# A change to a kernel

A Trainium2 kernel in Tile. Each change is traced through the code before it is run; then its result is given, and at the end why.

## The inputs

From the reference program:

~~~python
D_MODEL = 1024
BATCH = 1
SEQ = 1024
DEPTH = 1
DEC_BATCH = 8
DEC_SEQ = 4
PAST_LEN = 8192
PAGE_SIZE = 128
A_WIDTH = D_MODEL // 2
A_GROUPS = 4
A_GROUP_DIM = A_WIDTH // A_GROUPS
CHUNK = 128
B_HEADS = 8
HEAD_DIM = 64
B_WIDTH = B_HEADS * HEAD_DIM
KV_HEADS = 2
GQA = B_HEADS // KV_HEADS
BLOCK = 64
N_SELECT = 16
WINDOW = 512
CMP_HIDDEN = HEAD_DIM
N_KV_SLOTS = 6
N_PAGED_SLOTS = 4
QBLOCK = 128
D_FF = ((8 * D_MODEL // 3) + 127) // 128 * 128
CONV_W = 3
EPS = 1e-6
NEG = -1e30
FORCE_SCORE = 1e4
PAD_POS = -(2 ** 30)
KV_COLS = N_KV_SLOTS * KV_HEADS * HEAD_DIM
IN_COLS = 2 * A_WIDTH + B_WIDTH + KV_COLS + 3 * B_HEADS + 2 * D_MODEL
SPLIT_IDX = (2 * A_WIDTH, 2 * A_WIDTH + B_WIDTH, 2 * A_WIDTH + B_WIDTH + KV_COLS,
             2 * A_WIDTH + B_WIDTH + KV_COLS + 3 * B_HEADS)
kernel_name = "hybrid_gmlp_nsa_convffn_adaln_step"
~~~

The reference program's inputs, by name, type and shape:

~~~text
x_prompt: float32 [1, 1024, 1024]
x_sample: float32 [8, 4, 1024]
cache_kv: float32 [1, 640, 128, 4, 2, 64]
state_kv_win: float32 [1, 8, 512, 2, 2, 64]
state_ffn_conv: float32 [1, 8, 2, 5632]
page_table: int32 [8, 64]
c_prompt: float32 [1, 1024]
c_sample: float32 [8, 1024]
w_ada: float32 [1, 1024, 6144]
b_ada: float32 [1, 6144]
g_norm1: float32 [1, 1024]
w_in: float32 [1, 1024, 4376]
ln_v_g: float32 [1, 512]
ln_v_b: float32 [1, 512]
w_spatial: float32 [1, 4, 128, 128]
b_spatial: float32 [1, 4, 128]
cmp_pe: float32 [1, 2, 64, 64]
cmp_w1: float32 [1, 2, 64, 64, 64]
cmp_b1: float32 [1, 2, 64]
cmp_w2: float32 [1, 2, 64, 64]
cmp_b2: float32 [1, 2, 64]
w_branch_a: float32 [1, 512, 1024]
w_branch_b: float32 [1, 512, 1024]
w_out: float32 [1, 1024, 1024]
g_norm2: float32 [1, 1024]
w_up: float32 [1, 1024, 5632]
w_conv: float32 [1, 3, 5632]
b_conv: float32 [1, 5632]
w_down: float32 [1, 2816, 1024]
g_final: float32 [1024]
~~~

## The kernel

This version passes the check below. Parts that the changes do not touch are left out, as marked.

~~~python
from contextlib import ExitStack
import concourse.bass as bass
import concourse.tile as tile
from concourse import mybir
F32 = mybir.dt.float32
F32R = mybir.dt.float32r
BF = mybir.dt.bfloat16
I32 = mybir.dt.int32
AF = mybir.ActivationFunctionType
OP = mybir.AluOpType
AX = mybir.AxisListType
PSUM = bass.MemoryType.PSUM
R = 1056
NP = 1024
CH = ((0, 384), (384, 768), (768, 1056))
HR, HB = 528, 264
HQ = 304
# ... lines 18 to 20 left out
US = 2265
S2, S3 = 4, 2
EARLY = 8
TILES = (4, 5, 1, 6, 0, 7, 2, 3)
# ... lines 25 to 29 left out
class TP:
# ... lines 31 to 33 left out
    def __call__(self, shape, dt=F32, tag=None, bufs=None):
        TP.count += 1
        kw = {"name": f"t{TP.count}"}
        if tag is not None:
            kw["tag"] = tag
            kw["bufs"] = bufs
        return self.pool.tile(shape, dt, **kw)
    def release(self):
        self.pool.release()
def step_kernel(tc, A):
# ... lines 44 to 53 left out
    def behind(ins):
        queue = ExitStack()
        for i in ins:
            queue.enter_context(tc.issue_after(i.ins))
        return queue
    def new_pool(name, side=None):
        kw = {} if side is None else {"side": side}
        return TP(tc.alloc_tile_pool(name=name, bufs=1, reuse_waits="tile", **kw))
    dram = TP(tc.alloc_tile_pool(name="dram", bufs=1, space=bass.MemoryType.DRAM))
    def psum_pool(n):
        return TP(tc.alloc_tile_pool(name=f"psum{n}", bufs=1, reuse_waits="tile", space=PSUM))
    psum = psum_pool(0)
    def pA():
        return psum([128, 512], F32, "A", 4)
# ... lines 68 to 75 left out
    C = new_pool("consts")
    C2 = new_pool("consts2", "right")
    S = new_pool("slots")
    NS = 24
    def slot(dt=F32):
        return S([128, R], dt, "S", NS)
    ident = C([128, 128])
    pool.memset(ident, 1.0)
    pool.affine_select(out=ident, in_=ident, pattern=[[-1, 128]], compare_op=OP.is_equal,
                       fill=0.0, base=0, channel_multiplier=1)
    identb = C2([128, 128], BF)
# ... lines 87 to 89 left out
    maskb = C2([128, 256], BF)
    pool.memset(maskb, 0.0)
    pool.affine_select(out=maskb[:, 0:128], in_=maskb[:, 0:128], pattern=[[1, 128]],
                       compare_op=OP.is_gt, fill=NEG, base=0, channel_multiplier=-1)
    pool.affine_select(out=maskb[:, 128:256], in_=maskb[:, 128:256], pattern=[[-1, 128]],
                       compare_op=OP.is_ge, fill=NEG, base=0, channel_multiplier=1)
    rep = C2([128, 128])
    pool.memset(rep, 0.0)
    for kk in range(-3, 4):
        pool.affine_select(out=rep, in_=rep, pattern=[[-1, 128]], compare_op=OP.not_equal,
                           fill=1.0, base=32 * kk, channel_multiplier=1)
    cg4 = C2([128, 4])
# ... lines 102 to 104 left out
    cmp01 = C2([128, 8, 16], BF)
    pool.memset(cmp01, 1.0)
    pool.affine_select(out=cmp01, in_=cmp01, pattern=[[128, 8], [-64, 16]], compare_op=OP.is_ge,
                       fill=0.0, base=1 - 64, channel_multiplier=1)
    cmpadd = C2([128, 8, 16], BF)
    dve.tensor_scalar(cmpadd, cmp01, -1.0, -NEG, op0=OP.add, op1=OP.mult)
    tmpi = new_pool("ints", "right")
    pi = tmpi([128, 1], I32)
    pool.iota(pi, pattern=[[0, 1]], base=0, channel_multiplier=1)
    ci = tmpi([128, 128], I32)
    pool.iota(ci, pattern=[[1, 128]], base=0, channel_multiplier=0)
# ... lines 116 to 130 left out
    grp = C2([128, 128])
# ... lines 132 to 134 left out
    new_win = C2([128, 2, 32], BF)
# ... lines 136 to 140 left out
    new_sel = C2([128, 8, 32], BF)
# ... lines 142 to 146 left out
    old_win = C2([128, 4])
# ... lines 148 to 153 left out
    bt_sel = C2([128, 2, 128])
# ... lines 155 to 158 left out
    head01 = C2([128, 8])
    c_raw = col(0, 127)
    dve.tensor_scalar(head01, c_raw[:, 0:8], p_head, None, op0=OP.is_equal)
    tri32 = C2([128, 32])
# ... lines 163 to 166 left out
    tmpi.release()
    W = new_pool("weights", "right")
    wq, RAWS = sync, 4
    R1 = new_pool("r1", "right")
    R0 = new_pool("r0")
    hblk = R1([32, 2, 64])
    pool.memset(hblk, 1.0)
    pool.affine_select(out=hblk, in_=hblk, pattern=[[-16, 2], [0, 64]], compare_op=OP.is_ge,
                       fill=0.0, base=0, channel_multiplier=1)
    pool.affine_select(out=hblk, in_=hblk, pattern=[[16, 2], [0, 64]], compare_op=OP.is_ge,
                       fill=0.0, base=15, channel_multiplier=-1)
    cT = R0([128, 8, 9])
    sync.dma_start(cT, A["cT"])
    X = R0([128, 8, R])
    xs = [X[:, k] for k in range(8)]
    def x_load(c):
        a, b = CH[c]
# ... lines 184 to 187 left out
    bada = C2([128, 48])
# ... lines 189 to 191 left out
    sc = C2([128, 8, 32])
# ... lines 193 to 198 left out
    WP = 524
    def ada_load(ch, raw, per, queue):
        tiles = []
        for p0 in range(0, 8, per):
            t = raw()
            queue.dma_start(t, A["w_ada"][ch][:, p0 * 512:(p0 + per) * 512])
            tiles.append(t)
        return tiles
    def ada_chunk(ch, tiles, per, own, bank, bank2):
        ps = bank()
        for h in range(2):
            for g in range(4):
                k = 4 * h + g
                mm(ps[32 * g:32 * g + 32], sc[:, k], tiles[k // per][:, (k % per) * 512:(k % per + 1) * 512],
                   h == 0, h == 1)
        modev = own()
        yield act.copy(modev, ps)
# ... lines 216 to 254 left out
    def newton_rsqrt(v, n):
# ... lines 256 to 261 left out
        roots.append(dve.scalar_tensor_tensor(y, t, 1.5, y, op0=OP.add, op1=OP.mult))
# ... lines 263 to 270 left out
    def split(t, hi, lo):
        act.copy(hi, t)
        dve.tensor_tensor(lo, t, hi.bitcast(F32), op=OP.subtract)
    RB = R0([128, R])
    def x_stats(c):
        a, b = CH[c]
# ... lines 277 to 284 left out
    def x_mult(c):
        a, b = CH[c]
        for k in range(8):
            (pool if k % 3 == 2 else dve).tensor_tensor(xs[k][:, a:b], xs[k][:, a:b], RB[:, a:b], op=OP.mult)
    def wload(src, n):
        raw = W([128, WP], F32, "raw", RAWS)[:, 0:n]
        wq.dma_start(raw, src)
        hi = W([128, WP], F32R, "hi", 4)[:, 0:n]
        lo = W([128, WP], F32R, "lo", 4)[:, 0:n]
        split(raw, hi, lo)
        return hi, lo
    def rows_weights(ch):
        return [wload(A["w_rows"][ch][:, p0 * 262:(p0 + 2) * 262], 524) for p0 in range(0, 8, 2)]
    half = lambda: slot()[:, 0:1024]
    early = {ch: ada_load(ch, half, 2, sync) for ch in (0, 2, 1, 3)}
    wr = rows_weights(2)
    x_stats(0)
    for n, ch in enumerate((0, 2, 1, 3)):
        if n < 2:
            x_stats(n + 1)
        for _ in ada_chunk(ch, early[ch], 2, lambda: slot()[:, 0:512], pU, pT):
            pass
        if n == 1:
            with behind(roots[-1:]):
                for c in range(3):
                    x_mult(c)
    ptab = C2([8, 64], I32)
    act.dma_start(ptab, A["pt"])
    dve.tensor_scalar(ptab, ptab, 0, 639, op0=OP.max, op1=OP.min)
    w1s = [slot() for _ in range(4)]
# ... lines 315 to 318 left out
    w2 = C2([128, 2, 64])
# ... lines 320 to 322 left out
    b1 = C2([128, 1])
    act.dma_start(b1, A["b1"])
    b2k = C2([128, 1])
    for h in range(2):
        act.dma_start(b2k[64 * h:64 * h + 64], A["b2"][0:64])
    b2v = C2([128, 2, 64])
# ... lines 329 to 332 left out
    hh = [slot(F32R) for _ in range(8)]
    hl = [slot(F32R) for _ in range(8)]
    def h_tile(k, a, b):
# ... lines 336 to 345 left out
        hi = act.copy(hh[k][:, a:b], t)
        return hi, (pool if k % 3 == 2 else dve).tensor_tensor(hl[k][:, a:b], t, hh[k][:, a:b].bitcast(F32),
                                                                 op=OP.subtract)
    def weights_t(src, K):
        hi, lo = [], []
        for p0 in range(0, K, 4):
            n = min(4, K - p0)
            a, b = wload(src[:, p0 * 128:(p0 + n) * 128], n * 128)
            for i in range(n):
                hi.append(a[:, i * 128:(i + 1) * 128])
                lo.append(b[:, i * 128:(i + 1) * 128])
        return hi, lo
    def products(w, xh, xl, a, b, evac, behind=(), bank=pA):
        ps = bank()[:, 0:b - a]
        K = len(xh)
        for k in reversed(range(K)):
            with ExitStack() as queue:
                for step, ins in behind:
                    if K - 1 - k >= step:
# ... lines 365 to 369 left out
    def dense(src, K, xh, xl, evac, load_weights=weights_t):
        w = load_weights(src, K)
        for a, b in CH:
# ... lines 373 to 376 left out
    G = C2([128, 9, 24])
    vs_new = C2([128, 256])
    dve.memset(vs_new, 0.0)
    def rows(ch, steps=[(tt, k) for tt in range(9) for k in range(8)]):
        hi, lo = [], []
        for a, b in wr:
            for i in range(2):
                hi.append(a[:, i * 262:(i + 1) * 262])
                lo.append(b[:, i * 262:(i + 1) * 262])
        banks = {}
        for tt, k in steps:
            n = 128 if tt < 8 else 32
            c0 = tt * 128
            x0 = min(c0, R - 128)
            if k == 0:
                banks[tt] = pA()[:, 0:262]
            ps = banks[tt]
            mm(ps, hh[k][:, x0:x0 + 128], hi[k], k == 0, False)
            mm(ps, hh[k][:, x0:x0 + 128], lo[k], False, False)
            mm(ps, hl[k][:, x0:x0 + 128], hi[k], False, k == 7)
# ... lines 397 to 410 left out
            pool.dma_start(A["o_rows"][ch - 2][c0:c0 + n], rk)
# ... lines 412 to 422 left out
    KC, VC = slot(), slot()
# ... lines 424 to 427 left out
    b1t = C2([128, 1])
    pages, starts, freed = ([], [], []), [], {}
    def load_pages(items, after=None, share=(1, 4, 6), depth=2):
        for n in range(0, len(items), 4):
            i = items[n][2]
# ... lines 433 to 437 left out
                return nc.values_load_multi_w_load_instructions(
                    ptab[i // 64:i // 64 + 1, i % 64:i % 64 + 4], engines=[kind],
                    min_val=0, max_val=639, skip_runtime_bounds_check_because="the table was clamped on chip")[1]
            with ExitStack() as order:
                if len(before) >= depth:
                    order.enter_context(tc.issue_after(before[-depth].ins))
                if own and after is not None:
                    order.enter_context(tc.issue_after(after.ins))
                rs = load()
            for (dst, src, _), r in zip(items[n:n + 4], rs):
# ... lines 448 to 453 stand in the diff
        b, half = n // 2, n % 2
# ... lines 455 to 461 stand in the diff
            compress_load(n)
        st, home = paged.pop(n)
        ps = pU()
        for d in range(32):
            for s in range(2):
                m = mm(ps[64 * s:64 * s + 64, 0:128], w1(d, s),
                       st[:, :, s * 128 + 4 * d:s * 128 + 4 * d + 4], d == 0, d == 31)
            if d == 0 and hidden:
# ... lines 470 to 476 stand in the diff
    def compress_end(m=None, bank=None):
        n, g = hidden.pop()
        b, half = n // 2, n % 2
        q0 = 64 * half
        pt = (bank or (pT if n >= 14 else pU))()
        with behind([m] if m else []):
            for h in range(2):
                mm(pt[64 * h:64 * h + 64, 0:64], w2[:, 0], g[:, h], True, True)
            for h in range(2):
                mm(pt[q0:q0 + 64, 64 + 64 * h:128 + 64 * h], g[:, h], w2[:, 1], True, True)
        with tc.high_priority() if n >= 14 else ExitStack():
            dve.tensor_scalar(kc_of(b)[:, 64 * half:64 * half + 64], pt[:, 0:64], b2k, None, op0=OP.add)
# ... lines 489 to 494 left out
    for c in range(3):
        with behind(last):
            for k in range(8):
                last = h_tile(k, *CH[c])
        rows(2, [(tt, k) for h in (range(4), range(4, 8)) for tt in range(3 * c, 3 * c + 3) for k in h])
    R0.release()
    PG = new_pool("pages")
    with behind(last):
# ... lines 503 to 505 left out
    first = compress(0)
    kcb = C2([128, 2, 16])
    dve.memset(kcb, 0.0)
    vcb = C2([128, 4, 128])
    dve.memset(vcb, 0.0)
    ps = pU()
# ... lines 512 to 531 left out
    compress_act(*first)
    compress_load(1)
    R1.release()
    RV = new_pool("rv", "right")
    RV2 = new_pool("rv2", "right")
# ... lines 537 to 544 left out
    pool.affine_select(out=wsp, in_=wsp, pattern=[[0, 4], [1, 128]], compare_op=OP.is_ge,
                       fill=0.0, base=0, channel_multiplier=-1)
# ... lines 547 to 557 left out
    def step(n):
        compress_act(*compress(n))
        if n < 15:
            compress_load(n + 1)
    rows(0)
    wr = rows_weights(1)
    step(1)
    rows(1)
    step(2)
# ... lines 567 to 570 left out
        st = RV2([128, 6], F32, "bn", 2)[0:n]
        dve.bn_stats(st, vn[tt])
        dve.bn_aggr(mv[0:n, tt], st)
    vv = C2([128, 9])
# ... lines 575 to 587 left out
    sig_d = dram([16, 128, R])
    stored = []
    ya_d = dram([4, 128, R])
    for j in range(4):
        u = slot()
        dense(A["w_t"][j], 8, hh, hl,
# ... lines 594 to 603 left out
                                  bsp[:, j, None, :].to_broadcast([128, 4, 128]), op=OP.add)
            else:
                mm(ps[:, 0:32], vn[8][:, 128 * j:128 * j + 128], wsps[:, j].rearrange("p b t -> p (b t)"), True, True)
                dve.tensor_tensor(tmp[:, 0:32].rearrange("p (b t) -> p b t", t=4),
                                  ps[:, 0:32].rearrange("p (b t) -> p b t", t=4),
                                  bsp[:, j, None, 0:4].to_broadcast([128, 8, 4]), op=OP.add)
            uc = u[:, 512 * s:512 * s + w]
            pool.tensor_tensor(uc, uc, tmp[:, 0:w], op=OP.mult)
        pool.dma_start(ya_d[j], u)
        if j % 2 == 0:
# ... lines 614 to 621 stand in the diff
    dve.memset(QB, 0.0)
    k_new = C2([128, 2, 32])
    GR = C2([128, 2, 3])
# ... lines 625 to 632 stand in the diff
        gt = small(24, "sm24", 1).rearrange("p (a h) -> p a h", h=8)
        dve.tensor_tensor(gt, pt[:, 0:24].rearrange("p (b h) -> p b h", h=8),
                          head01[:, None, :].to_broadcast([128, 3, 8]), op=OP.mult)
        dve.tensor_reduce(GR[:, gr], gt, axis=AX.X, op=OP.add)
        g4 = small(4, "pg", 1)
        dve.tensor_scalar(g4, cg4, GR[:, gr, 1:2], None, op0=OP.mult)
        ps = bank()
        for i in range(4):
            b = 4 * gr + i
            mm(ps[32 * i:32 * i + 32, 0:128], QB[:, b].rearrange("p h t g -> p (h t g)"), kc_of(b), True, True)
        nm = small(1, "ps", 3)
        dve.tensor_reduce(nm, ps[:, 0:128], axis=AX.X, op=OP.max, negate=True)
        p = small(128, "pa", 3)
        su = small(1, "ps", 3)
        act.activation(p, ps[:, 0:128], AF.Exp, bias=nm, accum_out=su)
        r = small(1, "ps", 3)
# ... lines 649 to 651 left out
        yield US * 6
# ... lines 653 to 657 left out
        MA = small(128, "pa", 3)
# ... lines 659 to 661 left out
        m8 = small(8, "m8", 2)
        dve.max(m8, wk)
        dve.match_replace(wk, m8, wk, -1.0)
        m8 = small(8, "m8", 2)
# ... lines 666 to 671 left out
        pct = small(128, "pa", 3)
        act.copy(pct, pt[:, 0:128])
        yield US * 8
# ... lines 675 to 681 left out
        for i in range(4):
            mm(po[32 * i:32 * i + 32, 0:128], pct[:, 32 * i:32 * i + 32], vc_of(4 * gr + i), True, True)
        oc = small(128, "pa", 3)
        dve.tensor_scalar(oc, po[:, 0:128], GR[:, gr, 0:1], None, op0=OP.mult)
        yield US * 2.5
        pt = bank()
        mm(pt[:, 0:128], oc, ident, True, True)
        dve.tensor_copy(YCW[:, gr], pt[:, 0:128])
    first_blocks = blocks(0, pU)
    quarter = lambda ts, k0, c: [tuple(t[:, c:c + HQ] for t in (hh[k], hl[k])) for k in range(k0, k0 + 4)]
# ... lines 692 to 710 stand in the diff
        dve.tensor_tensor(f1, f0, h11, op=OP.add)
        dve.tensor_tensor(f1, f1, l11, op=OP.add)
        parts_into(f1, *T2[k])
        pool.tensor_tensor(e, h21, f1, op=OP.subtract)
        pool.tensor_tensor(e, e, l21, op=OP.add)
# ... lines 716 to 722 stand in the diff
            pool.tensor_tensor(d, l12, l11, op=OP.subtract)
            dve.tensor_tensor(g, h12, h11, op=OP.subtract)
# ... lines 725 to 731 stand in the diff
        for k in range(4):
            hi, lo = x[k]
            mm(ps, w[0][k], hi, first and k == 0, False, not (first and last))
# ... lines 735 to 749 stand in the diff
        add = lambda o, x, y: dve.tensor_tensor(o, x, y, op=OP.add)
        s1, s2 = sum_tile(0), sum_tile(1)
        pool.tensor_tensor(s1, a21, a22, op=OP.add)
        pool.tensor_tensor(s2, s1, a11, op=OP.subtract)
        w = weight_parts(a11)
        quarter_products(w, rest[0:4], plain[0], True, False)
        quarter_products(w, B11, X, True, True)
        act.copy(g[:, first], X)
        w = weight_parts(a12)
        quarter_products(w, rest[4:8], plain[0], False, True)
        quarter_products(w, B21, X, False, True)
# ... lines 761 to 773 stand in the diff
        s3, s4 = a21, a12
        pool.tensor_tensor(s3, a11, a21, op=OP.subtract)
        pool.tensor_tensor(s4, a12, s2, op=OP.subtract)
        yield
        if closing:
            w = weight_parts(a22)
            quarter_products(w, rest[4:8], plain[1], False, True)
            ev(g[:, third], plain[1])
            Y = pA()[:, 0:HQ]
            quarter_products(w, T4, Y, True, True)
            quarter_products(weight_parts(s1), B12, Z, True, True)
            ev(g[:, second], Z)
            quarter_products(weight_parts(s4), B22, Z, False, True)
            ev(t[:, second], Z)
            w = weight_parts(s2), weight_parts(s3)
            quarter_products(w[0], T2, S, True, True)
            for o in (t, g):
                add(o[:, second], g[:, first], o[:, second])
            add(t[:, second], S, t[:, second])
            quarter_products(w[1], T3, S, False, True)
            add(g[:, first], Y, g[:, first])
            add(g[:, second], S, g[:, second])
# ... lines 796 to 804 stand in the diff
        add(g[:, second], Z, g[:, second])
        w = weight_parts(a22)
# ... lines 807 to 815 stand in the diff
        yield t, g
    def gate(o, x):
        act.activation(o, x, AF.Tanh, scale=0.5)
    def scaled(o, x):
        act.mul(o, x, 0.125)
    def copied(o, x):
        if o is not x:
            act.copy(o, x)
    def query(j, q):
        for h in range(2):
            dve.tensor_copy(QB[64 * h:64 * h + 64, :, h, :, j],
                            q[64 * h:64 * h + 64, NP:R].rearrange("p (b t) -> p b t", t=4))
        pool.dma_start(q_d[j], q)
    def merge_gate(j, sg):
        dve.tensor_scalar(sg, sg, 0.5, 0.5, op0=OP.mult, op1=OP.add)
        stored.append(pool.dma_start(sig_d[j], sg))
    kr_of = []
    def key(j, kr):
        kr_of.append(kr)
        dve.tensor_copy(k_new[:, j], kr[:, NP:R])
        pool.dma_start(A["o_k"][j], kr)
# ... lines 837 to 865 stand in the diff
    KH, KL = [], []
    def key_tiles(j):
        k0, k1 = slot(F32R), slot(F32R)
        l0, l1 = slot(F32R), KX([128, NP], F32R) if j else slot(F32R)
        f = kr_of[j][:, 0:NP]
        for h, k, l in ((0, k0, l0), (1, k1, l1)):
            own, other = slice(64 * h, 64 * h + 64), slice(64 - 64 * h, 128 - 64 * h)
            act.copy(k[own, 0:NP], f[own])
            act.copy(k[other, 0:NP], f[own])
            dve.tensor_tensor(l[own, 0:NP], f[own], k[own, 0:NP].bitcast(F32), op=OP.subtract)
            dve.tensor_copy(l[other, 0:NP], l[own, 0:NP].bitcast(F32))
        KH.append((k0, k1))
        KL.append((l0, l1))
    def queries(i, l, qf=None):
        c0 = 128 * i
        qs = slot(F32R)
        if qf is None:
            dve.tensor_copy(qs[0:1, 0:1], l[0:1, 0:1].bitcast(F32))
        for j in range(4):
            q = qf[:, 128 * j:128 * j + 128] if qf is not None else qt[j][:, c0:c0 + 128]
            for h in range(2):
                own, other = slice(64 * h, 64 * h + 64), slice(64 - 64 * h, 128 - 64 * h)
                c = (4 * h + j) * 128
                act.copy(qs[own, c:c + 128], q[own])
# ... lines 890 to 897 stand in the diff
    PG.release()
    TR.release()
    W.release()
    KX = new_pool("kx", "right")
# ... lines 902 to 913 stand in the diff
    uses = []
    def page_buffer():
        n = len(uses)
        uses.append(None)
        assert n < 4 or uses[n - 4] is not None
        st = R3S([128, 4, 4, 256], F32, f"st{n % 4}", 1)
        return n, st, uses[n - 4] if n >= 4 else None
    YS = R3([128, 8, 32])
    near = {}
    def near_scores(gr):
        use, st, _ = page_buffer()
        st = st.rearrange("p a b c -> p (a b c)")
# ... lines 926 to 930 left out
        ps = pM()
# ... lines 932 to 960 left out
    def near_values(gr):
# ... lines 962 to 970 left out
        yield US * 2.5
# ... lines 972 to 981 left out
        use, st, after = page_buffer()
# ... lines 983 to 992 left out
        ps = pM()
# ... lines 994 to 1012 left out
    def sel_values(n, use, st, pst):
# ... lines 1014 to 1023 left out
        sel_state[b][2].append(o)
    def sel_merge(b):
# ... lines 1026 to 1030 left out
        yield US * 3
# ... lines 1032 to 1041 left out
        yield US * 4.5
# ... lines 1043 to 1051 left out
        yield US * 5
# ... lines 1053 to 1056 left out
    def ada_late():
        ch = next(ada_next)
        use, st, _ = page_buffer()
        st = st.rearrange("p a b c -> p (a b c)")
# ... lines 1061 to 1063 left out
        uses[use] = next(part)
        return part
    def v_of(kt, branch, h):
        c0 = (kt % 4) * 256 + branch * 128 + 64 * h
        return VV[kt // 4][:, c0:c0 + 64]
    tile_of = {}
    def qtile(i):
        tile_of[i] = [q_first if i == TILES[0] else queries(i, KL[1][0]), None]
        yield US * 0
        c0 = 128 * i
        ps = pM()
        for j in range(4):
            q = qf[:, 128 * j:128 * j + 128] if i == TILES[0] else qt[j][:, c0:c0 + 128]
# ... lines 1077 to 1092 left out
        yield US * 7
# ... lines 1094 to 1098 left out
    units = [(i, j) for i in TILES for j in range(4)]
    state = {}
    def span_of(i, branch):
        first = max(0, i - 4) if branch else 0
        return first, i + 1 - first
    def scores(n, branch, heads):
# ... lines 1105 to 1107 left out
        first, nk = span_of(i, branch)
        ps = pD()
        L = 128 * nk
        w = L if len(heads) == 2 else L // 2
        for c in range(2):
            h = heads[c % len(heads)]
            hd = 4 * h + j
            k0 = 128 * first + (0 if len(heads) == 2 else c * w)
# ... lines 1116 to 1124 left out
        P = slot()
# ... lines 1126 to 1143 left out
    def turn(n):
# ... lines 1145 to 1159 left out
        groups, rest = [], []
        for branch in range(2):
            nk = span_of(i, branch)[1]
            for k in range(0, nk, 4):
                w = min(4, nk - k)
                for h in range(2):
                    if w < 3:
                        rest.append((branch, h, k, w))
                    else:
                        groups.append([(branch, h, k, w)])
        while rest:
            take = []
            while rest and sum(p[3] for p in take) + rest[0][3] <= 4:
                take.append(rest.pop(0))
            groups.append(take)
# ... lines 1175 to 1183 left out
    def values(n):
# ... lines 1185 to 1192 left out
        for branch in range(2):
            first, nk = span_of(i, branch)
            for k in range(nk):
                for h in range(2):
                    mm(po[64 * h:64 * h + 64, 128 + 128 * branch:256 + 128 * branch], v_of(first + k, branch, h),
# ... lines 1198 to 1201 left out
        pool.tensor_tensor(qt[j][:, 128 * i:128 * i + 128], o[:, 0:128], o[:, 128:256], op=OP.add)
    pending = []
    def later(steps, wait):
        pending.append([spent[0] + wait, steps])
    def advance(p):
        wait = next(p[1], None)
# ... lines 1208 to 1215 left out
    def deal():
        nonlocal m
        one_more()
        if begin is not None and m < 33 and spent[0] >= max(begin + m * every, turned_at[0] + US * 1.2 if m else 0):
# ... lines 1220 to 1223 left out
    held, turned, turned_at = {}, {}, [0]
    def sel_step(m):
        if m:
# ... lines 1227 to 1230 left out
            if m % 4 == 0:
                later(sel_merge(m // 4 - 1), US * 2.5)
        if m < 32:
            held[m] = sel_scores(m)
            turned_at[0] = float("inf")
            def turning():
                turned[m] = sel_turn(m, held[m][2])
                turned_at[0] = spent[0]
                yield from ()
            later(turning(), US * 3)
    UNIT, SEL = 1504, 6400
    every = UNIT * sum(i + 2 + min(i + 1, 5) for i, _ in units[2:]) // 32 + SEL
    begin, m = None, 0
    ya, ah, al = [], [], []
    def ya_load():
        for i in (0, 2):
            use, st, _ = page_buffer()
            st = st.rearrange("p a b c -> p (a b c)")[:, 0:2 * R].rearrange("p (j r) -> p j r", r=R)
# ... lines 1249 to 1251 left out
        use, st, _ = page_buffer()
        st = st.rearrange("p a b c -> p (a b c)").rearrange("p (m c) -> p m c", c=512)
        sync.dma_start(st, A["w_ba"].rearrange("m p c -> p m c"))
        return st
    def ya_split(j):
        a, l = slot(F32R), slot(F32R)
        split(ya[j], a, l)
        ah.append(a)
        al.append(l)
    def near_turning(gr):
        near_turn(gr)
        yield from ()
    def step(n):
        nonlocal begin, wba
        ds, gs = attend(n), turn(n - 1)
        if n % 4 == 2 and n + 2 < len(units):
            later(qtile(units[n + 2][0]), 0)
        if ds:
            deal()
            ds.pop(0)()
        deal()
        if n >= 2:
            while tile_of[units[n - 2][0]][1] is None:
                hurry()
            values(n - 2)
        if gs:
            norm(n - 1)
        if n == 2:
            begin = spent[0]
        if n in (2, 6):
            near_scores(n // 4)
            later(near_turning(n // 4), US * 4.5)
        if n in (3, 7):
            later(near_values(n // 4), 0)
            one_more()
        rounds = max((len(gs) + 1) // 2, len(ds), 1)
        if n % 4 == 1 and n < 32:
            later(ada_late(), US * 2.5)
        if n >= len(units):
            for j in range(4)[2 * (n - len(units)):2 * (n - len(units)) + 2]:
                ya_split(j)
        for r in range(rounds):
            for _ in range(2):
                deal()
                if gs:
                    gs.pop(0)()
            deal()
            if ds:
                ds.pop(0)()
        if n == 0:
            while hidden:
                hurry()
            later(blocks(1, pM), 0)
        if n == len(units) - 1:
            wba = ya_load()
    wba = None
    with tc.manual_schedule(engines={mybir.EngineType.PE}):
        later(qtile(TILES[0]), 0)
        one_more()
# ... lines 1311 to 1317 stand in the diff
            m += 1
            sel_step(m - 1)
        ma = []
        def branch_a(m, bank):
            w = slot(F32R)
            split(wba[:, m], w[:, 0:512], w[:, 512:1024])
            w = [[w[:, c + 128 * k:c + 128 * k + 128] for k in range(4)] for c in (0, 512)]
            t = slot()
            dve.tensor_copy(t[0:1, 0:1], al[3].bitcast(F32)[0:1, R - 1:R])
            sync.dma_start(t, sig_d[m])
            for a, b in CH:
# ... lines 1329 to 1332 left out
            ma.append(t)
# ... lines 1334 to 1337 left out
    psum.release()
    psum = psum_pool(2)
    for gr in range(2):
        for j in range(4):
            for h in range(2):
                own = slice(64 * h, 64 * h + 64)
                dve.tensor_tensor(
                    qt[j][own, NP + 16 * gr:NP + 16 * gr + 16].rearrange("p (b t) -> p b t", t=4),
# ... lines 1346 to 1348 left out
    for m in range(3, 8):
        branch_a(m, pA)
    R3S.release()
    R3.release()
    KX.release()
    C2.release()
    W = new_pool("weights3", "right")
    def raw_load(src, late=lambda t: t):
        t = late(W([128, 512], F32, "raw", 6))[:, 0:src.shape[1]]
        sync.dma_start(t, src)
        return t
    def weights(src, K, late=lambda t: t):
        w = [], []
        for k in range(0, K, 4):
            hi, lo = parts(raw_load(src[:, 128 * k:128 * min(k + 4, K)], late))
            w[0].extend(hi)
            w[1].extend(lo)
        return w
    def parts(x):
        n = x.shape[1]
        hi, lo = (W([128, 512], F32R, tag, 4)[:, 0:n] for tag in ("hi", "lo"))
        split(x, hi, lo)
        return [[t[:, c:c + 128] for c in range(0, n, 128)] for t in (hi, lo)]
    N2 = new_pool("n2")
    R4 = new_pool("r4")
    for j in range(4):
        a, l = slot(F32R), slot(F32R)
        split(qt[j], a, l)
        yh.append(a)
        yl.append(l)
    mh = [R4([128, R], F32R) for _ in range(8)]
    ml = [R4([128, R], F32R) for _ in range(8)]
    late = []
    for m in range(8):
        t = slot()
        dve.tensor_copy(t[0:1, 0:1], yl[3].bitcast(F32)[0:1, R - 1:R])
        sync.dma_start(t, sig_d[8 + m])
        def evac(a, b, ps, t=t, m=m):
            ins = dve.tensor_tensor(t[:, a:b], t[:, a:b], ps, op=OP.mult)
            pool.tensor_tensor(t[:, a:b], ma[m][:, a:b], t[:, a:b], op=OP.add)
            late.append(lambda: split(t[:, a:b], mh[m][:, a:b], ml[m][:, a:b]))
# ... lines 1390 to 1395 left out
    def residual(x, f, gate, a, b, ps, base):
        e = min(b, NP)
        dve.scalar_tensor_tensor(x[:, a:e], ps[:, 0:e - a], gate[:, f, 0:1], base[:, a:e], op0=OP.mult, op1=OP.add)
        if b > NP:
            t = C([128, 8, 4], F32, "rt", 2)
            dve.tensor_tensor(t, ps[:, NP - a:R - a].rearrange("p (b t) -> p b t", t=4),
                              gate[:, f, 1:9, None].to_broadcast([128, 8, 4]), op=OP.mult)
            dve.tensor_tensor(x[:, NP:R].rearrange("p (b t) -> p b t", t=4),
                              base[:, NP:R].rearrange("p (b t) -> p b t", t=4), t, op=OP.add)
# ... lines 1405 to 1415 left out
    x1 = [slot() for _ in range(8)]
    x1_d = dram([8, 128, R])
# ... lines 1418 to 1420 left out
    hr = [slot() for _ in range(8)]
    BS = [slot(F32R) for _ in range(8)]
# ... lines 1423 to 1430 left out
    for a, b in CH:
# ... lines 1432 to 1444 left out
    R4.release()
    N2.release()
    R5 = new_pool("r5")
    T2, T3, T1 = ([R5([128, R], F32R) for _ in range(4)] for _ in range(3))
    R5B = new_pool("r5b")
# ... lines 1450 to 1453 left out
    ff_d = dram([22, 128, R])
    copied = []
    def half_products(w, x, banks, behind=(), start=True):
        steps = list(behind)
        for c in range(2):
            with ExitStack() as queue:
                for step, ins in behind:
                    if c >= step:
                        queue.enter_context(tc.issue_after(ins.ins))
                for k in range(4):
                    hi, lo = (x[k][:, HR * i + HB * c:HR * i + HB * c + HB] for i in range(2))
                    ps = banks[c][:, 0:HB]
                    mm(ps, w[0][k], hi, start and k == 0, False, not start)
                    mm(ps, w[0][k], lo, False, False, not start)
                    mm(ps, w[1][k], hi, False, k == 3, not start)
# ... lines 1469 to 1474 left out
    def pieces(up, half):
        if half == 0:
# ... lines 1477 to 1481 left out
    def conv(n, up):
        us = up[:, 1026:RU].rearrange("p (b t) -> p b t", t=6)
        copied.append(pool.tensor_copy(cout[:, n, 0:2], up[:, 1024:1026]))
# ... lines 1485 to 1491 left out
    def first_products(j, behind=()):
        t = slot()
        X = [pA(), pA()]
        for i in range(2):
            half_products([w[4 * i:4 * i + 4] for w in early[j]], BS[4 * i:4 * i + 4], X,
                          behind[1:] if i else behind[0:1], not i)
# ... lines 1498 to 1500 left out
    def pair_weights(j):
        a11, a12, a21, a22 = (raw_load(A["w_up"][n][:, c:c + 512]) for n in (j, 22 + j) for c in (0, 512))
# ... lines 1503 to 1505 left out
        t0, t1 = (R5B([128, RU], F32, "acc", 2) if j == 0 else slot() for _ in range(2))
        s1, s2, s3, s4 = t0[:, 0:512], t0[:, 512:1024], t1[:, 0:512], t1[:, 512:1024]
        def add_up():
            eng = pool if j else dve
            eng.tensor_tensor(s1, a21, a22, op=OP.add)
            eng.tensor_tensor(s2, s1, a11, op=OP.subtract)
            eng.tensor_tensor(s3, a11, a21, op=OP.subtract)
            eng.tensor_tensor(s4, a12, s2, op=OP.subtract)
        if j:
            add_up()
        return cst, (a11, a12, a22), (s1, s2, s3, s4), add_up
    def pair(j, cst, raws, sums, add_up, begun=None):
        (a11, a12, a22), (s1, s2, s3, s4) = raws, sums
# ... lines 1519 to 1524 left out
        def add(up, half, banks, other):
            for o, c, c0, n in pieces(up, half):
                dve.tensor_tensor(o, by4(banks[c][:, c0:c0 + n], n), other(c, c0, n), op=OP.add)
# ... lines 1528 to 1531 left out
        S, Z = [pT(), pT()], [pU(), pU()]
        if begun is None:
            X = [pA(), pA()]
# ... lines 1535 to 1538 left out
            product(s2, T2, S)
            add(ua, 1, S, p1)
# ... lines 1541 to 1543 left out
            product(s3, T3, S, False)
            add(ug, 1, S, p1)
            product(s1, T1, Z)
            add(ug, 1, Z, half_of(ug))
            product(a22, T4, S, False)
            add(ug, 0, S, p1)
# ... lines 1550 to 1552 left out
        else:
            p1, u3 = part_of(begun, 0), part_of(begun, HR)
            act.copy(ua[:, 2:2 + HR], begun[:, HR:R])
            product(s2, T2, S)
            add(ua, 1, S, p1)
            if j:
                product(s1, T1, Z)
                product(s3, T3, S, False)
                other = p1
            else:
                S, Z = Z, S
                product(s3, T3, S)
                other = half_of(ua)
            for c, c0, n in [(c, c0, n) for _, c, c0, n in pieces(ua, 1)]:
                dve.tensor_tensor(u3(c, c0, n), by4(S[c][:, c0:c0 + n], n), other(c, c0, n), op=OP.add)
            if j == 0:
                Z = [pT(), pT()]
                product(s1, T1, Z)
            add(ug, 1, Z, u3)
            X = [pA(), pA()]
            product(a22, T4, X)
# ... lines 1574 to 1582 left out
        pool.tensor_tensor(a[:, NP:R].rearrange("p (b t) -> p b t", t=4), sa, sg, op=OP.mult)
        pool.dma_start(ff_d[j], a[:, 0:R])
# ... lines 1585 to 1590 left out
    b2 = lambda k: hr[k][:, HR:R]
    T4, B22, F = [], [], []
    def turned(x, t):
        act.copy(t[:, 0:HR], x)
        dve.tensor_tensor(t[:, HR:R], x, t[:, 0:HR].bitcast(F32), op=OP.subtract)
        return t
    def sums_of(k):
        h2_tile(k, *done)
        h2_tile(4 + k, *done)
        f = slot()
        F.append((f[:, 0:HR], f[:, HR:R]))
        dve.tensor_tensor(F[k][0], b2(4 + k), b2(k), op=OP.subtract)
        dve.tensor_tensor(F[k][1], F[k][0], b1(k), op=OP.add)
        turned(F[k][1], T2[k])
    loaded = [pair_weights(0)]
    begun = [first_products(0, [(1, m1), (0, m1), (1, m2)])]
    sums_of(0)
    with behind(last_root):
        loaded[0][3]()
    begun.append(first_products(1, [(0, m2), (0, m2), (0, m2)]))
    sums_of(1)
    early.append(weights(A["w_up"][2], 8))
    sums_of(2)
    begun.append(first_products(2))
    early.append(weights(A["w_up"][3], 8))
    sums_of(3)
    begun.append(first_products(3))
# ... lines 1618 to 1622 left out
    for k in range(4):
        dve.tensor_tensor(b1(4 + k), b1(4 + k), F[k][1], op=OP.subtract)
        T4.append(turned(b1(4 + k), slot(F32R)))
    for k in range(4):
        B22.append(turned(b2(4 + k), slot(F32R)))
    for n, j in enumerate(PAIRS):
        end = pair(j, *(pair_weights(j) if j else loaded[0]), begun[j] if j < len(begun) else None)
# ... lines 1630 to 1638 left out
    def ff_pair(c):
        (a, b), k0 = CH[c], len(ff[c])
        w = b - a
        for k in (k0, k0 + 1):
            home = (0 if k < 6 else 1, 2 if k < 6 else 0 if k < 16 else 1, 0 if k < 6 else 1 if k < 16 else 2)[c]
            t = R6([128, 768], F32R, "ff", 16) if home == 1 else R6B([128, 768], F32R, "ff", 6) if home else slot(F32R)
            hi, lo = t[:, 0:w], t[:, 384:384 + w]
            sync.dma_start(lo.bitcast(F32), ff_d[k][:, a:b])
            split(lo.bitcast(F32), hi, lo)
            ff[c].append((hi, lo))
    def down_weights(m, k0, n):
        wd[m].extend(zip(*weights(A["w_down"][m][:, 128 * k0:128 * (k0 + n)], n, late)))
    def down(m, f, ps, k0, k1, behind=()):
        for k in range(k0, k1):
            with ExitStack() as queue:
                for step, ins in behind:
                    if k >= step:
# ... lines 1656 to 1659 left out
    def y_tile(m, rb, a, b, row=None):
        if m in YP[a == CH[2][0]]:
# ... lines 1662 to 1664 left out
        (act if m % 2 and a == CH[2][0] else sync).dma_start(A["o_y"][m][:, a:b], x1[m][:, a:b])
# ... lines 1666 to 1670 left out
    R5B.release()
    R5.release()
    N2 = new_pool("n2", "right")
    R6 = new_pool("r6")
    R6B = new_pool("r6b")
    x1 = [slot() for _ in range(8)]
    done = None
    for n, (a, b) in enumerate(CH):
# ... lines 1679 to 1683 left out
        banks = {}
        for m in range(8):
            banks[m] = pA()[:, 0:b - a]
            if n == 0 and m < 2:
                continue
            if n == 0 and m == 2:
                for k in range(0, 22, 4):
# ... lines 1691 to 1693 left out
                    for i in range(3):
                        down(i, ff[n], banks[i], k, min(k + 4, 22))
# ... lines 1696 to 1701 left out
            else:
# ... lines 1703 to 1705 left out
                down(m, ff[n], banks[m], 0, 22, () if not done else ((12, m1),) if m == 0 else ((2, m2),))
            for i in range(3) if n == 0 and m == 2 else (m,):
                residual(x1[i], i, gate2, a, b, banks.pop(i), x1[i])
# ... lines 1709 to 1731 left out
    R6B.release()
    R6.release()
    N2.release()
    S.release()
    W.release()
    C.release()
    psum.release()
    dram.release()
def layouts(np, i):
    f = {}
    c = np.ascontiguousarray
    f["xT"] = np.concatenate([i["x_prompt"][0], i["x_sample"].reshape(32, 1024)], 0).T.reshape(8, 128, R)
# ... lines 1744 to 1751 left out
    def stat(a):
        K, M = a.shape
# ... lines 1754 to 1757 left out
    for n in range(4):
        a = np.concatenate([data[n], g[:, 6 * n:6 * n + 6]], 1)
        rows.append(a.reshape(8, 128, 262).transpose(1, 0, 2).reshape(128, 8 * 262))
# ... lines 1761 to 1784 left out
    return {k: c(a) for k, a in f.items()}
_OUTS = {
    "o_y": (8, 128, R), "o_rows": (2, R, 256), "o_k": (2, 128, R), "o_wsk": (8, 128, 512), "o_wsv": (8, 512, 128),
    "o_vch": (32, 512), "o_conv": (128, 44, 18),
}
def kernel(**inputs):
# ... lines 1791 to 1793 left out
    arrays = layouts(np, {k: np.asarray(v) for k, v in inputs.items()})
    nc = bacc.Bacc("TRN2", target_bir_lowering=False, num_devices=1)
    args = {}
    for k, a in arrays.items():
        args[k] = nc.dram_tensor(k, a.shape, mybir.dt.from_np(a.dtype), kind="ExternalInput").ap()
    for k, s in _OUTS.items():
# ... lines 1800 to 1803 left out
    y = r["o_y"].reshape(1024, R).T
    rows, kt = r["o_rows"], r["o_k"]
    ksel, kwin = kt[0].T, kt[1].T
    kv = np.stack([rows[0][:, 0:128], rows[0][:, 128:256], ksel, rows[1][:, 0:128]], 1).reshape(R, 4, 2, 64)
    win = np.stack([kwin, rows[1][:, 128:256]], 1).reshape(R, 2, 2, 64)
# ... lines 1809 to 1815 left out
~~~

## The check

Each version is built for the chip and then run in the instruction-level simulator with its race detector on. The run must end, and the outputs must be finite and agree with the reference within bounds. A version can fail by a data race, a semaphore race, a deadlock, NaN or inf, wrong values, a read of memory that it has not written, or a refusal by the build. The simulator fills memory that was never written with NaN and refuses most reads of bytes that still belong to an earlier tile. Tile gives a tile its slot at its first write; tiles of one tag take their slots in the order in which the code first writes them, while other ready work may be reordered; a deadlock over slots is found when the kernel is built.

## Change 1, to the kernel above

~~~diff
--- before.py
+++ after.py
@@ -448,6 +448,8 @@
                 d = queue.dma_start(dst, src[bass.ds(r, 1)].rearrange("g p c -> p (g c)"))
             before.append(d)
             starts.append(d)
+    def small(w, tag, bufs):
+        return C2([128, w], F32, tag, bufs)
     hidden = []
     paged = {}
     def compress_load(n):
@@ -455,7 +457,7 @@
         home = "a"
         st = PG([128, 32, 256], F32, "st", 1)
         load_pages([(st[:, i], A["pcmp"], b * 64 + half * 32 + i) for i in range(32)], freed.get(home),
-                   (1, 4, 6) if n < 4 else ())
+                   (1, 4, 6) if n < 4 else (1,))
         paged[n] = st, home
     def compress(n):
         if n not in paged:
@@ -470,7 +472,7 @@
                 compress_end(m)
         return n, ps, home
     def compress_act(n, ps, home):
-        g = small(128, "pa", 3).rearrange("p (h c) -> p h c", h=2) if n == 15 else PG([128, 2, 64], F32, "g", 1)
+        g = small(128, "pa", 3).rearrange("p (h c) -> p h c", h=2)
         freed[home] = act.activation(g.rearrange("p h n -> p n h"), ps[:, 0:128].rearrange("p (n h) -> p n h", h=2),
                                      AF.Gelu_apprx_tanh, bias=b1t)
         hidden.append((n, g))
@@ -614,8 +616,6 @@
             step(3 + j // 2)
     RV2.release()
     RV.release()
-    W.release()
-    W = new_pool("weights2", "right")
     TR = new_pool("tr", "right")
     q_d = dram([4, 128, R])
     QB = C2([128, 8, 2, 4, 4])
@@ -625,8 +625,6 @@
     GS = C2([128, 8])
     MB = C2([128, 8, 32])
     YCW = C2([128, 2, 128])
-    def small(w, tag, bufs):
-        return C2([128, w], F32, tag, bufs)
     def blocks(gr, bank):
         pt = bank()
         mm(pt[:, 0:24], bt_sel[0:32, gr], G[0:32, 8], True, True)
@@ -692,19 +690,15 @@
     B11, B12, B21, B22 = quarter(hh, 0, 0), quarter(hh, 0, HQ), quarter(hh, 4, 0), quarter(hh, 4, HQ)
     T2, T3, T4 = ([(TR([128, HQ], F32R), TR([128, HQ], F32R)) for _ in range(4)] for _ in range(3))
     f32 = lambda x: (x[0].bitcast(F32), x[1].bitcast(F32))
-    homes = [0]
-    def out_tile():
-        homes[0] += 1
-        return TR([128, R], F32, "o", 1) if homes[0] % 3 == 0 else slot()
-    def sum_tile(i):
-        return TR([128, 512], F32, f"sum{i}", 1)
+    sum_tile = lambda i: TR([128, 512], F32, f"sum{i}", 1)
     def parts_into(x, hi, lo):
         act.copy(hi, x)
         dve.tensor_tensor(lo, x, hi.bitcast(F32), op=OP.subtract)
-    def sums_of(k, e):
+    def sums_of(k):
         (h11, l11), (h12, l12), (h21, l21), (h22, l22) = (f32(x[k]) for x in (B11, B12, B21, B22))
-        t = TR([128, R], F32, "o", 1)
+        t = slot()
         f0, f1, d = (t[:, HQ * i:HQ * i + HQ] for i in range(3))
+        e = sum_tile(k % 2)[:, 0:HQ]
         pool.tensor_tensor(d, l22, l12, op=OP.subtract)
         dve.tensor_tensor(f0, h22, h12, op=OP.subtract)
         dve.tensor_tensor(f0, f0, d, op=OP.add)
@@ -716,7 +710,7 @@
         parts_into(f0, *T3[k])
         parts_into(e, *T4[k])
     def last_sums():
-        t = TR([128, R], F32, "o", 1)
+        t = slot()
         for k in range(4):
             (h11, l11), (h12, l12) = (f32(x[k]) for x in (B11, B12))
             g, d = (t[:, c:c + HQ] for c in ((0, HQ), (HQ, 2 * HQ))[k % 2][0:1] + (2 * HQ,))
@@ -725,7 +719,7 @@
             dve.tensor_tensor(g, g, d, op=OP.add)
             parts_into(g, *B12[k])
     def weight_parts(x):
-        hi, lo = (W([128, 512], F32R, tag, 3) for tag in ("hi", "lo"))
+        hi, lo = (W([128, WP], F32R, tag, 4)[:, 0:512] for tag in ("hi", "lo"))
         split(x, hi, lo)
         return [[t[:, c:c + 128] for c in range(0, 512, 128)] for t in (hi, lo)]
     def quarter_products(w, x, ps, first, last):
@@ -735,15 +729,29 @@
             mm(ps, w[0][k], lo, False, False, not (first and last))
             mm(ps, w[1][k], hi, False, last and k == 3, not (first and last))
     rest = [tuple(t[:, 2 * HQ:R] for t in (hh[k], hl[k])) for k in range(8)]
-    def pair_load(m, n):
+    def raw_weights(items):
         raws = []
-        for j, c in ((m, 0), (n, 0), (n, 512), (m, 512)):
-            raws.append(W([128, 512], F32, "raw", 4))
+        for j, c in items:
+            raws.append(W([128, WP], F32, "raw", RAWS)[:, 0:512])
             pool.dma_start(raws[-1], A["w_t"][j][:, c:c + 512])
         return raws
-    def pair(raws, ev, opening=False, closing=False):
+    def pair_load(m, n):
+        return raw_weights(((m, 0), (n, 0), (n, 512), (m, 512)))
+    def plain_output(raws, ev, between):
+        out = slot()
+        banks = [pA()[:, 0:b - a] for a, b in CH]
+        for half in range(2):
+            w = weight_parts(raws[half])
+            for (a, b), ps in zip(CH, banks):
+                x = [(hh[k][:, a:b], hl[k][:, a:b]) for k in range(4 * half, 4 * half + 4)]
+                quarter_products(w, x, ps, half == 0, half == 1)
+                if half:
+                    ev(out[:, a:b], ps)
+            between(half)
+        return out
+    def pair(raws, ev, closing=False):
         a11, a21, a22, a12 = raws
-        g, t = out_tile(), out_tile()
+        g, t = slot(), slot()
         first, second, third = slice(0, HQ), slice(HQ, 2 * HQ), slice(2 * HQ, R)
         plain = [pA()[:, 0:R - 2 * HQ] for _ in range(2)]
         X, S, Z = pA()[:, 0:HQ], pT()[:, 0:HQ], pT()[:, 0:HQ]
@@ -761,13 +769,9 @@
         ev(t[:, third], plain[0])
         ev(t[:, first], X)
         yield t, g
-        if opening or closing:
+        if closing:
             quarter_products(weight_parts(a21), rest[0:4], plain[1], True, False)
-        if opening:
-            quarter_products(weight_parts(a22), rest[4:8], plain[1], False, True)
-            ev(g[:, third], plain[1])
-            yield
-        if not (opening or closing):
+        else:
             quarter_products(weight_parts(s2), T2, S, True, True)
             add(t[:, second], S, g[:, first])
             quarter_products(weight_parts(a21), rest[0:4], plain[1], True, False)
@@ -796,9 +800,6 @@
             add(g[:, first], S, g[:, first])
             yield t, g
             return
-        if opening:
-            quarter_products(weight_parts(s2), T2, S, True, True)
-            add(t[:, second], S, g[:, first])
         quarter_products(weight_parts(s3), T3, S, False, True)
         add(g[:, second], S, g[:, first])
         quarter_products(weight_parts(s1), B12, Z, True, True)
@@ -807,9 +808,8 @@
         quarter_products(w, T4, S, False, True)
         add(g[:, first], S, g[:, first])
         ev(g[:, 0:2 * HQ], g[:, 0:2 * HQ])
-        if not opening:
-            quarter_products(w, rest[4:8], plain[1], False, True)
-            ev(g[:, third], plain[1])
+        quarter_products(w, rest[4:8], plain[1], False, True)
+        ev(g[:, third], plain[1])
         quarter_products(weight_parts(s4), B22, Z, False, True)
         add(t[:, second], Z, t[:, second])
         ev(t[:, second], t[:, second])
@@ -837,29 +837,29 @@
         if j == 1:
             for b in range(8):
                 pool.dma_start(A["o_wsk"][b][:, 508:512], kr[:, NP + 4 * b:NP + 4 * b + 4])
-    n = 5
-    PAIR = [(4, 5), (6, 7)] + [(10 + 2 * i, 11 + 2 * i) for i in range(8)] + [(9, 8)]
+    plain_raws = raw_weights(((4, 0), (4, 512), (5, 0), (5, 512)))
+    query(0, plain_output(plain_raws[0:2], scaled, lambda half: sums_of(half)))
+    step(5)
+    query(1, plain_output(plain_raws[2:4], scaled, lambda half: sums_of(2 + half)))
+    last_sums()
+    PAIR = [(6, 7)] + [(10 + 2 * i, 11 + 2 * i) for i in range(8)] + [(9, 8)]
     raws = pair_load(*PAIR[0])
-    for i in range(11):
-        fn, ev, base = ((query, scaled, 4) if i < 2 else (merge_gate, gate, 10) if i < 10 else
+    for i in range(10):
+        fn, ev, base = ((query, scaled, 4) if i < 1 else (merge_gate, gate, 10) if i < 9 else
                         (key, lambda o, x: act.copy(o, x), 8))
-        work = pair(raws, ev, i == 0, i == 10)
-        tiles = next(work)
+        work = pair(raws, ev, i == 9)
+        next(work)
+        if 0 < i < 9:
+            step(6 + i)
+        next(work)
         if i == 0:
-            for k in range(4):
-                sums_of(k, tiles[k % 2][:, HQ:2 * HQ])
-            next(work)
-            last_sums()
-        if i < 10:
-            step(n)
-            n += 1
-        next(work)
-        if i < 10:
+            step(6)
+        if i < 9:
             raws = pair_load(*PAIR[i + 1])
         out = next(work)
         for x, j in sorted(zip(out, PAIR[i]), key=lambda p: p[1]):
             fn(j - base, x)
-        if i in (5, 6, 7, 8):
+        if i in (4, 5, 6, 7):
             next(first_blocks, None)
     for b in range(8):
         pool.dma_start(A["o_wsv"][b][508:512], vs_new[4 * b:4 * b + 4, 128:256])
@@ -890,8 +890,10 @@
                 dve.tensor_tensor(qs[other, c:c + 128], q[own], qs[own, c:c + 128].bitcast(F32), op=OP.subtract)
         return qs
     qf = slot()[:, 0:512]
-    sync.dma_start(qf.rearrange("p (j c) -> p j c", j=4),
-                   q_d[:, :, 128 * TILES[0]:128 * TILES[0] + 128].rearrange("j p c -> p j c"))
+    fourteen = freed["a"]
+    with behind([fourteen]):
+        sync.dma_start(qf.rearrange("p (j c) -> p j c", j=4),
+                       q_d[:, :, 128 * TILES[0]:128 * TILES[0] + 128].rearrange("j p c -> p j c"))
     q_first = queries(TILES[0], None, qf)
     key_tiles(0)
     compress_act(*compress(15))
@@ -902,12 +904,13 @@
     R3 = new_pool("r3", "right")
     key_tiles(1)
     qt = [slot() for _ in range(4)]
-    for j in range(4):
-        sync.dma_start(qt[j], q_d[j])
     VV = [slot(), slot()]
-    for i in range(2):
-        sync.dma_start(VV[i][:, 0:1024].rearrange("p (k c) -> p k c", c=256),
-                       A["o_rows"][1][512 * i:512 * i + 512].rearrange("(k p) c -> p k c", p=128))
+    with behind([fourteen]):
+        for j in range(4):
+            sync.dma_start(qt[j], q_d[j])
+        for i in range(2):
+            sync.dma_start(VV[i][:, 0:1024].rearrange("p (k c) -> p k c", c=256),
+                           A["o_rows"][1][512 * i:512 * i + 512].rearrange("(k p) c -> p k c", p=128))
     psum.release()
     psum = psum_pool(1)
     R3S = new_pool("r3s")
@@ -1311,7 +1314,7 @@
         def ending():
             compress_end(None, pM)
             yield from ()
-        later(ending(), US)
+        later(ending(), US * 6)
         for n in range(len(units) + AHEAD):
             step(n)
         while m < 33:
~~~

### Trace

1. Hunks in order.
- a. `small` is defined before `compress_load`: pool C2, tags as passed.
- b. `load_pages` share for n>=4 goes from `()` to `(1,)`: the DMA queue of page loads into PG "st".
- c. `compress_act`: `g` always comes from C2 tag "pa" (3 slots), no longer PG "g".
- d. `W.release()` and "weights2" are removed: the first W (raw, hi, lo; 4 bufs of 524 columns) stays under TR.
- e. Old `small` definition removed.
- f. `out_tile` removed; `sums_of` takes `t` from tag "S" and `e` from TR "sum0"/"sum1".
- g. `last_sums`: `t` from "S".
- h. `weight_parts`: W hi/lo [128,524], 4 bufs, sliced to 512.
- i. `raw_weights`, `plain_output` (three "A" banks); `pair` outputs from "S".
- j, k, l. `opening` branches removed.
- m. Outputs 4 and 5 by `plain_output`; PAIR has 10 entries; steps renumbered.
- n, o. `qf`, `qt`, `VV` loads are traced inside `behind([fourteen])`, with `fourteen = freed["a"]`.
- p. `later(ending(), US * 6)`.

2. Indices (m). Before: step(1..4), then n=5 at i=0 up to 14 at i=9. After: step(5), step(6) at i=0, step(6+i) for i=1..8 gives 7..14; `compress(15)` follows. All 16 are present. Base: i=0, (6,7) minus 4 gives query 2,3; i=1, (10,11) gives gates 0,1; i=8, (24,25) gives 14,15; i=9, (9,8) gives keys 1,0. `first_blocks` advances at i=4..7, after steps 10..13, as old i=5..8 did with n=10..13. Closed.

3. `plain_output` values (i). Half 0 uses `w_t[4][:, 0:512]` with hh[0..3], half 1 columns 512:1024 with hh[4..7]; widths 384, 384, 288 fit a bank. Start only at half 0, k=0; each chunk owns a bank, so no second start clears its bits. `last_sums` overwrites B12, a view of hh/hl columns 304:608, k=0..3; it is written after both `plain_output` calls, whose matmuls read those columns, and Tile orders the write after the reads. "A" has 4 slots, 3 held; the second call's banks wait only on `ev` of the first. T2, T3, T4 are written for k=0..3 before pair 0 reads them.

4. W and TR slots (d, f, h). Raw: four `plain_raws` fill 4 slots; `pair_load` follows once the splits have read them, and those splits need nothing later on the Pool queue. `e` in sum0/sum1: k=0,1,0,1, each read last by `parts_into(e, *T4[k])`, before `s1`, `s2` are written. W stays below TR, and `TR.release()` precedes `W.release()`.

5. SBUF. Old weights2: (4+3+3) x 2048 = 20480 B. Kept W: 12 x 2096 = 25152 B, +4672. TR loses "o": 4224 B. PG loses "g": 512 B. Net about -64 B before padding. The total cannot be formed; growth is small.

6. Tag "S" (24 slots; f, g, i). In this phase hh, hl hold 16, w1s 4 (used until `compress(15)`), KC, VC 2: 22, so 2 free. The removed `out_tile` put every third output in TR "o"; does its removal starve "S"? `plain_output`: `out` is first written in half 1, after `sums_of(0)` wrote its `t`, which is done by its own reads. `sums_of(1)` takes the second slot; `query` frees `out` by DMA. In the pairs `g` and `t` take both slots; pair i+1 first writes `g` via `act.copy(g[:, first], X)`, which waits for the DMA in `fn` of pair i. That DMA needs only earlier work. At i=9 both `kr` tiles stay, but hh/hl end there, freeing 16. No cycle; only less overlap. Any further holder in left-out lines is not shown.

7. Tag "pa" (3 slots; c), the main suspicion. `g_n` is written in `compress_act(n)` and read in `compress_end` during step n+1. Steps 0..9: at most two live. With `blocks(0)`, segments run after steps 10, 11, 12, 13.
- After step 10: g10 live; segment 1 writes `p`. Live: g10, p.
- Step 11: `compress(11)` ends g10; g11 written. Live: p, g11. Segment 2 writes `MA`: three. Then `pct = small(128, "pa", 3)` with `act.copy(pct, pt[:, 0:128])` is written before `yield US * 8`, a fourth tile.
- `pct` needs p, g11 or MA released. g11 is read only in `compress_end` of step 12. `pct` is a copy of a PSUM tile, by its later use as lhsT a transpose of `p`; the producing lines 666 to 671 are left out. MA feeds `wk` inside segment 2, for the printed `max` and `match_replace`; whether segment 3 (675 to 681) reads MA or p is left out.
- Step 12: g12 is written after `compress_end(11)` can free g11; that needs PE work of `compress(12)` d=0 and a pU bank. So if p and MA both outlive segment 2, `pct` can get g11's slot only if the scheduler moves `compress(12)` ahead and a pU bank is free for `compress_end(11)`. Then g12 needs a slot while p, MA, pct could be held until segment 3.
- Segment 3 writes `oc` while reading `po`, after the matmuls have read `pct`; it does not depend on g12, but write order puts g12 before `oc`. Three holders past `oc` would be required for a cycle; `pct` is freed by its matmuls, which need no "pa" slot, though they need a pU bank.
- pU: `compress(12)` holds `ps` until g12 is written; `compress_end` and `po` need another. The count of pU is left out. In the passing code, oc with three slots needed one of p, MA, pct free, which `pct` gives alone, so this does not settle it. On the printed lines, p's last plausible reader precedes `pct`, leaving g plus two.

8. Late phase (p). g15 was in "pa" before. Step 0 runs `while hidden: hurry()` before `later(blocks(1, pM), 0)`, so `compress_end` precedes `blocks(1)` and kc/vc of batch 7 are written before being read, whatever the delay. g14 is ended inside `compress(15)`.

9. Issue edges (n, o). `fourteen` is the ScalarE activation of step 14; the DMAs sit on sync. `issue_after` adds an edge only for instructions on the activation's own engine, so it adds none to these sync DMAs and forms no cycle. Data waits on `q_d` and `o_rows` remain tracked.

10. Share `(1,)` (b). It changes which queue loads a group of pages; the selecting lines 433 to 437 are left out. Destinations `st[:, i]` are disjoint for i=0..31, and "st" reuse waits on its readers' release. `after` is `freed["a"]`, an earlier activation.

11. Weighing. No printed line yields a race, wrong value or unwritten read. The riskiest new access is `g` in "pa" during steps 11 to 13 beside p, MA, pct; it closes through `compress_end(m)` at `d == 0` freeing the previous g, provided p is released by its transpose. Second is "S" at exactly 24 of 24. Either would show as a build deadlock, possible but not certain. The forecast is a pass.

Verdict before the run: it passes the check (chance of passing: 62 in 100).

### Result

The version passed the check. It also gave the right result on a Trainium2 chip.

## Why change 1 passed

A near version deadlocked:

~~~text
DeadlockException: Deadlock detected!
Tile t3131_23522 (needed by I-23523, InstMemset from kernel.py::242) is waiting for a slot of tag 'rs' of pool 'consts' (bufs=3); all of that tag's slots are held by t2043_15789, t2112_16174, t2189_16583.
Tile t453_3947 (needed by I-4012, InstActivation from kernel.py::821) is waiting for a slot of tag 'S' of pool 'slots' (bufs=24); all of that tag's slots are held by t143_546, t144_547, t145_548, t146_549, t154_573, t155_574, t156_575, t157_576, t158_577, t159_578, t160_579, t161_580, t162_581, t163_582, t164_583, t165_584, t166_585, t167_586, t168_587, t169_588, t172_592, t173_593, t418_3493, t452_3946.
[cut]
~~~

From that version to this one:

~~~diff
--- before.py
+++ after.py
@@ -449,4 +449,6 @@
             before.append(d)
             starts.append(d)
+    def small(w, tag, bufs):
+        return C2([128, w], F32, tag, bufs)
     hidden = []
     paged = {}
@@ -471,5 +473,5 @@
         return n, ps, home
     def compress_act(n, ps, home):
-        g = small(128, "pa", 3).rearrange("p (h c) -> p h c", h=2) if n == 15 else PG([128, 2, 64], F32, "g", 1)
+        g = small(128, "pa", 3).rearrange("p (h c) -> p h c", h=2)
         freed[home] = act.activation(g.rearrange("p h n -> p n h"), ps[:, 0:128].rearrange("p (n h) -> p n h", h=2),
                                      AF.Gelu_apprx_tanh, bias=b1t)
@@ -624,6 +626,4 @@
     MB = C2([128, 8, 32])
     YCW = C2([128, 2, 128])
-    def small(w, tag, bufs):
-        return C2([128, w], F32, tag, bufs)
     def blocks(gr, bank):
         pt = bank()
@@ -691,6 +691,5 @@
     T2, T3, T4 = ([(TR([128, HQ], F32R), TR([128, HQ], F32R)) for _ in range(4)] for _ in range(3))
     f32 = lambda x: (x[0].bitcast(F32), x[1].bitcast(F32))
-    sums = slot()
-    sum_tile = lambda i: sums[:, 512 * i:512 * i + 512]
+    sum_tile = lambda i: TR([128, 512], F32, f"sum{i}", 1)
     def parts_into(x, hi, lo):
         act.copy(hi, x)
~~~

The tightest place is tag "S", `NS = 24`. During the pairs `hh` and `hl` hold 16 slots, `w1s` 4, `KC` and `VC` 2: 22, leaving 2. The change removes `out_tile`, so `g, t = slot(), slot()` need both at once: neither goes to `fn` before the last `yield t, g`. The line that keeps the count at 24 is `sum_tile = lambda i: TR([128, 512], F32, f"sum{i}", 1)`, which keeps `s1`, `s2` and `e` out of "S".

The near version had `sums = slot()`, a tile first written in `sums_of(0)` and read until the last pair. That makes 22 + 1 + 2 = 25. The message lists 24 holders: 22 early tiles, then t418_3493 (likely `sums`) and t452_3946 (`g` of the first pair, numbered just before `t` by `g, t = slot(), slot()`), while t453_3947, needed by the activation at line 821 of the near version (`act.mul(o, x, 0.125)` in `scaled`, called as `ev(t[:, third], plain[0])`, the first write of `t`), waits. The held output is released only after the pair ends, which needs the waiting tile. The wait on 'rs' is likely downstream.

The rule is from the code's count and the message: tiles of one tag that must be live together cannot exceed `bufs`. That deadlock was found in the build, so no program reached a chip. Reverting only the `sum_tile` line: not run.

The trace in hindsight. The forecast was right. Step 6 decided it: 16 + 4 + 2 = 22 held, 2 free, both taken by `g` and `t`; step 4 placed the sums in TR. Step 11 ranked "pa" above "S"; the near version's message names "S", and the trace did not tie the zero margin to `sum_tile`. Step 7 rested on left-out lines and a guess about the last reader of `p`; steps 5, 6 and 10 also left unprinted lines open. The build settles that space fits and that neither "pa", pU nor "S" deadlocks; the chip run gave right values.

To carry over. When a change moves tiles into or out of a shared tag, count the long-lived holders plus the tiles that must be live together in each phase against `bufs`. One more long-lived tile at zero margin deadlocks the build.
